# A change to a kernel

A Trainium2 kernel in Tile. Each change is traced through the code before it is run; then its result is given, and at the end why.

## The inputs

From the reference program:

~~~python
D_MODEL = 1024
BATCH = 1
SEQ = 512
DEPTH = 2
N_MIXERS = 2
D_FF = ((8 * D_MODEL // 3 + 127) // 128) * 128
HALF_STEP = 0.5
RMS_EPS = 1e-6
MASK_VALUE = -1e30
NSA_HEAD_DIM = 64
NSA_HEADS = D_MODEL // NSA_HEAD_DIM
NSA_KV_HEADS = NSA_HEADS // 4
NSA_GROUP = NSA_HEADS // NSA_KV_HEADS
CMP_BLOCK = 32
CMP_STRIDE = 16
CMP_HIDDEN = NSA_HEAD_DIM
SEL_BLOCK = 64
N_SELECT = 16
WINDOW = 512
Q_BLOCK = 32
FORCED_SCORE = 1e4
NSA_IN = NSA_HEADS * NSA_HEAD_DIM + 6 * NSA_KV_HEADS * NSA_HEAD_DIM + 3 * NSA_HEADS
RWKV_HEAD_DIM = 64
RWKV_HEADS = D_MODEL // RWKV_HEAD_DIM
DECAY_LORA = max(32, int(round(1.8 * D_MODEL ** 0.5 / 32)) * 32)
AAA_LORA = max(32, int(round(1.8 * D_MODEL ** 0.5 / 32)) * 32)
GATE_LORA = max(32, int(round(0.6 * D_MODEL ** 0.8 / 32)) * 32)
GN_EPS = 64e-5
RWKV_IN = 3 * D_MODEL + DECAY_LORA + AAA_LORA + GATE_LORA
kernel_name = 'hybrid_nsa_rwkv7_macaron_sandwich'
_first_inputs = setup_inputs
_narrow_inputs = setup_inputs
~~~

The reference program's inputs, by name, type and shape:

~~~text
x: float32 [1, 512, 1024]
ffn1_norm_pre: float32 [2, 1024]
ffn1_w_gu: float32 [2, 1024, 5632]
ffn1_w_down: float32 [2, 2816, 1024]
ffn1_norm_post: float32 [2, 1024]
mix_norm_pre: float32 [2, 1024]
nsa_w_in: float32 [1, 1024, 2608]
nsa_pe_k: float32 [1, 32, 64]
nsa_w_ck1: float32 [1, 32, 64, 64]
nsa_w_ck2: float32 [1, 64, 64]
nsa_pe_v: float32 [1, 32, 64]
nsa_w_cv1: float32 [1, 32, 64, 64]
nsa_w_cv2: float32 [1, 64, 64]
nsa_w_out: float32 [1, 1024, 1024]
rwkv_mu: float32 [1, 6, 1024]
rwkv_w_in: float32 [1, 1024, 3360]
rwkv_w0: float32 [1, 1024]
rwkv_w_w2: float32 [1, 64, 1024]
rwkv_a0: float32 [1, 1024]
rwkv_w_a2: float32 [1, 64, 1024]
rwkv_w_g2: float32 [1, 160, 1024]
rwkv_k_k: float32 [1, 1024]
rwkv_k_a: float32 [1, 1024]
rwkv_r_k: float32 [1, 16, 64]
rwkv_gn_w: float32 [1, 1024]
rwkv_gn_b: float32 [1, 1024]
rwkv_w_out: float32 [1, 1024, 1024]
mix_norm_post: float32 [2, 1024]
ffn2_norm_pre: float32 [2, 1024]
ffn2_w_gu: float32 [2, 1024, 5632]
ffn2_w_down: float32 [2, 2816, 1024]
ffn2_norm_post: float32 [2, 1024]
~~~

## The kernel

This version passes the check below. Parts that the changes do not touch are left out, as marked.

~~~python
import math
from itertools import chain
from contextlib import ExitStack
import numpy as np
import concourse.bass as bass
import concourse.tile as tile
from concourse import mybir
from concourse.masks import make_identity
F32 = mybir.dt.float32
F32R = mybir.dt.float32r
AF = mybir.ActivationFunctionType
OP = mybir.AluOpType
AX = mybir.AxisListType
PSUM = bass.MemoryType.PSUM
P = 128
S = 512
D = 1024
KT = D // P
FF = 2816
FT = FF // P
NB = S // P
CH = 1024
TAIL = 3
NRAW = 3
NW = 4
# ... lines 26 to 29 left out
C = 64
GN_EPS = 64e-5
# ... lines 32 to 40 left out
NSP = 9
NSQ = 5
NPT = 6
def weave(first, *others, every=1):
    for i, _ in enumerate(first):
        for g in others:
            if i % every == 0:
                next(g, None)
class Fill:
    def __init__(self, *gs):
        self.all = (i for g in gs for i in g)
# ... lines 52 to 56 left out
class Net:
    def __init__(self, ctx, tc, io):
        self.tc, self.nc, self.io = tc, tc.nc, io
        nc = self.nc
        self.const = ctx.enter_context(tc.tile_pool(name="const", bufs=1))
        self.act = ctx.enter_context(tc.tile_pool(name="act", bufs=1))
        self.ps = ctx.enter_context(tc.tile_pool(name="ps", bufs=4, space=PSUM))
        dram = ctx.enter_context(tc.tile_pool(name="park", bufs=1, space=bass.MemoryType.DRAM))
        self.hpark = dram.tile([S, D], F32, name="hpark")
        self.dram = dram
        self.ident = self.const.tile([P, P], F32, name="ident")
        self.mhalf = self.const.tile([P, 16], F32, name="mhalf")
        nc.vector.memset(self.mhalf, -0.5)
        self.wpool = ctx.enter_context(tc.tile_pool(name="wpool", bufs=1))
        self.chunk = 0
        self.stack = []
        self.turn = {}
        self.kinds = KINDS
        self.pins = {}
        self.first = []
    def cst(self, name):
        c0, n, rows = CONST[name]
# ... lines 79 to 83 left out
    def pop(self, n=1):
        for _ in range(n):
            self.stack.pop().__exit__(None, None, None)
# ... lines 87 to 104 left out
        self.slots = self.push("slots")
    def bank(self, kind="bank"):
        k = self.kinds[kind]
        i = self.turn.get(kind, 0)
        self.turn[kind] = i + 1
        tag = f"p{k[i % len(k)]}"
        return self.ps.tile([P, 512], F32, tag=tag, name=tag, bufs=1)
    def slot(self, dtype=F32, shape=(P, S)):
        return self.slots.tile(list(shape), dtype, tag="slot", name="slot", bufs=self.nslots)
    def small(self, shape, name, bufs=4, dtype=F32):
        return self.work.tile(list(shape), dtype, tag=name, name=name, bufs=bufs)
# ... lines 116 to 133 stand in the diff
            (eng or nc.vector).tensor_sub(lo, raw, hi.bitcast(F32))
        return raw, hi, lo
    def ahead(self, c0):
        c, self.chunk = self.chunk, c0
        for _ in range(4):
            raw = self.raw_weights()
            hi, lo = [[self.slot(F32R) for _ in range(2)] for _ in range(2)]
            for i in range(2):
                self.split(raw[:, S * i:S * i + S], hi[i], lo[i])
            self.first.append((raw, hi, lo))
        self.chunk = c
    def gain(self, name, i, tag):
        g = self.hpool.tile([P, D], F32, tag=tag, name=tag)
        self.nc.sync.dma_start(out=g, in_=self.io[name][i:i + 1, :].to_broadcast([P, D]))
# ... lines 148 to 155 stand in the diff
    def xn(self):
        return self.work.tile([P, D], F32, name="xn", bufs=4)
    def early_pair(self):
        t = self.xn().bitcast(F32R)
        return t[:, 0:S], t[:, S:2 * S]
    def junk(self):
        return self.small([P, 512], "junk", 1)
    def rstd(self, src, half=1.0):
        nc = self.nc
        ss = self.small([P, 2], "ss")
        for q in range(2):
            nc.scalar.activation(self.junk(), src[q], AF.Square, scale=1.0 / (half * math.sqrt(D)),
                                 accum_out=ss[:, q:q + 1])
        r = self.small([P, 2], "rstd")
        nc.vector.tensor_scalar(r[:, 0:1], ss[:, 0:1], ss[:, 1:2], 1e-6 / half ** 2, op0=OP.add, op1=OP.add)
        nc.gpsimd.tensor_tensor(r[:, 1:2], r[:, 0:1], self.mhalf[:, 0:1], op=OP.pow)
        return r[:, 1:2]
    def prenorm(self, b, g, alone=False):
        nc = self.nc
        lo, hi = [slice(q * 512, q * 512 + 512) for q in range(2)]
# ... lines 176 to 184 left out
    def by_feat(self, x, q, kind):
        t = self.bank(kind)
        for j in range(4):
            kt = q * 4 + j
            self.nc.tensor.transpose(t[:, j * P:(j + 1) * P], x[:, kt * P:(kt + 1) * P], self.ident)
        return t.rearrange("p (k c) -> p k c", k=4)
    def to_feat(self, b, x, xh, xl, kind=None):
        for q in range(2):
            tv = self.by_feat(x, q, kind or ("bank", "bank", "sc", "pt")[b])
            ks, tb = slice(q * 4, q * 4 + 4), slice(b * P, b * P + P)
# ... lines 195 to 205 left out
    def to_x(self, name, i, g=None):
        xh = self.act.tile([P, KT, S], F32R, name="xh")
        xl = self.act.tile([P, KT, S], F32R, name="xl")
        g = g or self.gain(name, i, "gpre")
        def after(b, alone=False):
            self.to_feat(b, self.prenorm(b, g, alone), xh, xl)
        return xh, xl, after
    def feat_tile(self, out, xh, xl, w=None, ts=slice(0, S)):
        raw, hi, lo = w or self.weights()
        part = lambda t, k: t[k // 4][:, P * (k % 4):P * (k % 4) + P] if isinstance(t, list) else t[:, P * k:P * k + P]
        for kt in range(KT):
# ... lines 217 to 223 left out
        pb = [self.bank() for _ in range(4)]
        for th in range(2):
# ... lines 226 to 228 left out
    def tok_proj(self, n, src, gpost, half, after, ahead=False):
# ... lines 230 to 292 left out
        sa, sb = self.xn(), self.xn()
        s1, s2, s3, s4 = sa[:, 512:1024], sa[:, 0:512], sb[:, 0:512], sb[:, 512:1024]
        ws = []
        def pair(src, n):
            hi = self.wpool.tile([P, CH], F32R, name="whi", bufs=NW)
# ... lines 298 to 308 left out
        def prod(bank, w, h, x, more=False):
# ... lines 310 to 312 left out
        A, B, E = [self.bank(k) for k in ("sa", "sb", "se")]
        p, q = [self.small([P, S], "sp", NSQ) for _ in range(2)]
        p1, p2, q1, q2 = p[:, 0:H], p[:, H:S], q[:, 0:H], q[:, H:S]
# ... lines 316 to 331 left out
    def ffn(self, xh, xl, gpost, after, ahead=False):
# ... lines 333 to 357 left out
    def nsa(self, xh, xl):
        nc, io = self.nc, self.io
# ... lines 360 to 391 left out
            cw[t] = [self.wpool.tile([P, CH], F32, tag="raw", name="raw", bufs=NRAW).rearrange("p (i c) -> p i c", i=16),
                     loc.tile([P, 16], F32, name=f"cpe{t}"), loc.tile([64, P], F32, name=f"cw2{t}")]
# ... lines 394 to 521 left out
        def turned(g):
            tp = self.bank()
            for b in range(NB):
                nc.tensor.transpose(tp[:, b * P:b * P + P], scs[g][:, b].rearrange("p u n -> p (u n)"), self.ident)
            pcts[g] = scs[g].rearrange("p b u n -> p (b u n)")
            nc.scalar.activation(pcts[g], tp, AF.Copy)
            yield
        def biases(g):
            for u in range(4):
                t = loc.tile([P, S], F32, name="bias", bufs=NBIAS)
# ... lines 532 to 581 left out
        def combine(g):
# ... lines 583 to 594 left out
            for j in range(2):
# ... lines 596 to 602 left out
                for br, dst in ((0, y), (1, o[:, 1, j])):
                    bc = self.bank("sc")
# ... lines 605 to 609 left out
        def steps(*gs):
            for g in gs:
                yield from g
# ... lines 613 to 620 left out
        self.kinds = NSA_KINDS
        bias, sums, ps, os = {}, {}, {}, {}
        fill = Fill(vproj(), gproj(), compressed(0), qproj(2), turned(0), qproj(3), compressed(1), kproj(1, 0), turned(1),
# ... lines 624 to 627 left out
        for r, (g, b, _, brs) in enumerate(rounds):
            ahead, m = iter(()), 0
            if r + 1 < len(rounds):
                f, c, items, _ = rounds[r + 1]
# ... lines 632 to 650 left out
        self.kinds = KINDS
        self.pop(2)
        return opair
    def to_u(self, name, i):
        u = self.act.tile([P, KT, S], F32, tag="xh", name="xh")
        g = self.gain(name, i, "gpre")
        def after(b):
            x = self.prenorm(b, g)
            for q in range(2):
                tv = self.by_feat(x, q, "bank" if b < 2 else ("sc", "pt")[b - 2])
                o = u[:, q * 4:q * 4 + 4, b * P:(b + 1) * P]
                if q or b < 2:
                    self.nc.scalar.activation(o, tv, AF.Copy)
                else:
                    self.nc.vector.tensor_copy(o, tv)
        return u, after
    def rwkv(self, u, layer):
        nc, io = self.nc, self.io
        KAPPA = math.exp(-0.5)
# ... lines 670 to 676 stand in the diff
        vp = self.push("rwkv")
        big = lambda: vp.tile([P, D], F32, tag="big", name="big", bufs=8)
        two = lambda: vp.tile([P, D], F32, tag="two", name="two", bufs=2)
        ab = lambda: vp.tile([P, 4 * D], F32, tag="ab", name="ab", bufs=4)
        tmp = lambda: vp.tile([P, S], F32, name="tmp", bufs=4)
        halves = lambda t: [t.bitcast(F32R)[:, S * i:S * i + S] for i in range(2)]
        self.xn = big
        self.junk = lambda: vp.tile([P, 512], F32, tag="tb", name="junk", bufs=2)
        prm = vp.tile([P, 19 * KT], F32, name="prm")
        nc.sync.dma_start(out=prm[:, 0:12 * KT], in_=io["rwkv_prm"])
        mu = lambda i, kt: prm[:, i * KT + kt:i * KT + kt + 1]
        omu = lambda i, kt: mu(13 + i, kt)
        par = lambda i, j: prm[:, (6 + i) * KT + j:(6 + i) * KT + j + 1]
        W0, A0, KK, KA, RK, GB, OKA = range(7)
        for d, s, n in ((6 + OKA, 6 + KA, 1), (13, 0, 6)):
            nc.vector.tensor_scalar(prm[:, d * KT:(d + n) * KT], prm[:, s * KT:(s + n) * KT], -1.0, 1.0,
# ... lines 693 to 701 stand in the diff
        nc.sync.dma_start(out=ind.rearrange("p k h -> p (k h)"), in_=self.cst("ind"))
        sel = vp.tile([64, CH], F32R, name="sel")
        st = big()
        nc.sync.dma_start(out=st[0:64], in_=self.cst("sel"))
        nc.gpsimd.tensor_copy(sel, st[0:64])
        keep = big()[:, 0:S]
        nc.vector.memset(keep, 1.0)
        nc.vector.memset(keep[:, 0:S:C], 0.0)
        vpark = self.dram.tile([S, D], F32, name="vpark")
        gpark = self.dram.tile([P + 32, S], F32, name="gpark")
# ... lines 712 to 714 left out
        pc = vp.tile([P, KT, NC], F32, name="pc")
        bonx = vp.tile([P, NC, KT, 2], F32, name="bonx")
        v3 = lambda t: t.rearrange("p (c t) -> p c t", t=C)
        turn = [0]
        def either():
            turn[0] += 1
            return nc.vector if turn[0] % 3 else nc.gpsimd
        def mix(i, kt, eng):
            t = big()
            h, l = halves(t)
            x = vp.tile([P, S], F32, tag="tb", name="tb", bufs=2)
            nc.scalar.activation(x, u[:, kt, :], AF.Copy, scale=omu(i, kt))
            nc.vector.scalar_tensor_tensor(x[:, 1:], u[:, kt, 0:S - 1], mu(i, kt), x[:, 1:], op0=OP.mult, op1=OP.add)
            nc.scalar.activation(h, x, AF.Copy)
            eng.tensor_sub(l, x, h.bitcast(F32))
            return h, l
        AB = [[ab().rearrange("p (j c t) -> p j c t", j=4, c=NC) for _ in range(2)] for _ in range(2)]
        sides = lambda j: [t[:, j % 4] for t in AB[j // 4]]
        def decay():
            self.chunk = base
            view = lambda t: t.rearrange("p (k c) -> p k c", k=KT)
            w = view(self.raw_weights())
            wm = [view(self.wpool.tile([P, CH], F32R, name="whi", bufs=NW).bitcast(F32)) for _ in range(2)]
            for r in range(2):
                for i, t in zip((16 + r, 3 + r), wm):
                    m = prm[:, i * KT:(i + 1) * KT].rearrange("p (k o) -> p k o", o=1).to_broadcast([P, KT, 64])
                    nc.vector.tensor_tensor(t[:, :, own[r]], w[:, :, own[r]], m, op=OP.mult)
            pb = self.bank()
            for th in range(2):
                t0 = HS * th
                for kt in range(KT):
                    nc.tensor.matmul(pb[:, t0:t0 + HS], wm[0][:, kt, :], u[:, kt, t0:t0 + HS],
                                     start=kt + th == 0, stop=False, skip_group_check=True)
                t1 = max(t0, 1)
                for kt in range(KT):
                    nc.tensor.matmul(pb[:, t1:t0 + HS], wm[1][:, kt, :], u[:, kt, t1 - 1:t0 + HS - 1],
                                     start=False, stop=th == 1 and kt == KT - 1, skip_group_check=True)
                yield
            xs = halves(big())
            t = tmp()
            nc.scalar.activation(t[0:64], pb[0:64], AF.Tanh)
            for r, src in enumerate((t[0:64], pb[64:128])):
                nc.scalar.activation(xs[r][own[r]], src, AF.Copy)
                nc.vector.tensor_sub(xs[r][own[1 - r]], src, xs[r][own[r]].bitcast(F32))
            self.chunk = base + 3
            w2 = [self.weights() for _ in range(2)]
            for j in range(KT):
                js = slice(j * P, j * P + P)
# ... lines 763 to 781 stand in the diff
            for n, r0, pb in zip((P, 32), (0, P), pbs):
# ... lines 783 to 793 stand in the diff
                em = v3(tmp())
                nc.scalar.activation(em, cum, AF.Exp, scale=kap[:, 0:1])
                nc.scalar.activation(A[:, :, C:], cum, AF.Exp, scale=kap[:, 1:2])
                nc.gpsimd.tensor_mul(A[:, :, 0:C], aa, em)
                nc.vector.tensor_scalar(aa, aa, par(KA, j), par(OKA, j), op0=OP.mult, op1=OP.add)
# ... lines 799 to 811 stand in the diff
                            xs[kt] = mix(i, kt, eng())
                        for n in range(4):
                            ns, ws = slice(P * n, P * n + P), slice(512 * kk + P * n, 512 * kk + P * n + P)
                            if i == 2:
# ... lines 816 to 862 stand in the diff
                    c = HC * th + q % HC
                    for e in range(2):
                        nc.tensor.matmul(gb[own[e], q, :], B[own[e], c, 0:C], A[own[e], c, 0:C], start=True, stop=True)
                gs = vp.tile([P, 2 * HC, C], F32, tag="tb", name="tb", bufs=2)
                nc.vector.tensor_tensor(gs, gb, mask, op=OP.mult)
                nc.sync.dma_start(out=md[th][8 * jp:8 * jp + 8].rearrange("q e s t -> (e s) q t"), in_=gs)
# ... lines 869 to 890 stand in the diff
                    t = vp.tile([P, 256], F32, name="tmpi")[:, 0:n * m].rearrange("p (i k) -> p i k", i=n)
                    nc.gpsimd.tensor_tensor(t, ms[:, j, j + 1:32].rearrange("p (i o) -> p i o", o=1).to_broadcast([P, n, m]),
# ... lines 893 to 911 stand in the diff
                    for i in range(16):
                        for e in range(2):
                            r1, r2 = slice(64 * e, 64 * e + 32), slice(64 * e + 32, 64 * e + 64)
                            q = 16 * h + i
                            if w == 0:
                                nc.tensor.matmul(zv[r2, i, :], mt[r1, i, 32:64], t11[r1, q, :], start=True, stop=True)
                            else:
                                nc.tensor.matmul(zv[r1, i, :], z[r2, q, :], mt[r2, i, 32:64], start=True, stop=True)
                    for e in range(2):
                        r1, r2 = slice(64 * e, 64 * e + 32), slice(64 * e + 32, 64 * e + 64)
                        if w == 0:
# ... lines 923 to 929 stand in the diff
        def bonus():
            bon = self.bank("bon")
            for j in range(KT):
                A, B = sides(j)
                pr = tmp()
                nc.vector.scalar_tensor_tensor(v3(pr), A[:, :, C:], par(RK, j), B[:, :, C:], op0=OP.mult, op1=OP.mult)
                for b in range(NB):
                    nc.tensor.matmul(bon[:, 16 * b + 2 * j:16 * b + 2 * j + 2], pr[:, b * P:b * P + P],
                                     ind[:, j, 2 * j:2 * j + 2], start=True, stop=True)
                yield
            for b in range(NB):
                for r in range(2):
                    nc.vector.tensor_copy(bonx[hi, 2 * b + r].rearrange("p k e -> p (k e)"),
                                          bon[64 * r:64 * r + 64, 16 * b:16 * b + 16])
            yield
        def value(g, b, acc):
            t = tmp()
            if b % 2:
                nc.vector.tensor_copy(t, acc)
# ... lines 949 to 1058 stand in the diff
            raw, wh, wl = self.weights()
            gh, gl = halves(big())
            t = tmp()
            nc.sync.dma_start(out=t, in_=gpark[0:P])
            self.split(t, gh, gl)
            raw = self.raw_weights()
            wr, gr, t = self.wpool.tile([P, CH], F32R, name="whi", bufs=NW), halves(big())[0], tmp()
            for i in range(3):
                nc.sync.dma_start(out=t[32 * i:32 * i + 32], in_=gpark[P:P + 32])
            for x, y, q in ((wr, raw, 2), (gr, t, 1)):
                qs = slice(32 * q, 32 * q + 32)
                nc.scalar.activation(x[0:96], y[0:96], AF.Copy)
                nc.vector.tensor_sub(x[qs], y[qs], x[qs].bitcast(F32))
            terms = ((wh, gh), (wh, gl), (wl, gh), (wr[0:96], gr[0:96]))
            for jp in range(4):
                if jp % 2 == 0:
                    prs = ab().bitcast(F32R).rearrange("p (i w t) -> p i w t", i=4, w=2)
                ys = [tmp() for _ in range(2)]
# ... lines 1077 to 1083 stand in the diff
                        nc.scalar.activation(v3(ys[e][:, HS * th:HS * th + HS]), tv[:, :, e, :], AF.Identity,
                                             bias=par(GB, 2 * jp + e))
                for e in range(2):
                    i = 2 * jp + e
                    gp = self.bank("fin")
                    for n, (w, x) in enumerate(terms):
                        nc.tensor.matmul(gp, w[:, i * P:i * P + P], x, start=n == 0, stop=n == 3)
                    nc.vector.tensor_mul(ys[e], ys[e], gp)
                    pairs[i] = [prs[:, i % 4, w, :] for w in range(2)]
                    self.split(ys[e], *pairs[i])
                yield
# ... lines 1095 to 1112 stand in the diff
            nc.sync.dma_start(out=g, in_=io[nm][layer:layer + 1, :].to_broadcast([P, D]))
            gains.append(g)
        hh = ab().rearrange("p (b d) -> p b d", b=NB)
        self.h = [hh[:, b] for b in range(NB)]
        for b in range(NB):
            nc.sync.dma_start(out=self.h[b], in_=self.hpark[b * P:b * P + P, :])
        fin = finish()
        off = base + 31
        acc = [self.bank("g") for _ in range(4)]
        for kp in range(KT // 2):
            next(fin, None)
            self.chunk = off + kp
            w = self.weights()
            for kk in range(2):
                kt = 2 * kp + kk
                for b in range(NB):
                    self.mm3(acc[b], [t[:, b * P:b * P + P] for t in pairs[kt]],
                             [t[:, 512 * kk:512 * kk + 512] for t in w[1:]], kt == 0, kt == KT - 1)
        weave(fin)
        self.chunk = off + 4
        ws = [self.weights() for _ in range(4)]
        xh, xl = [self.act.tile([P, KT, S], F32R, tag=t, name=t) for t in ("xh", "xl")]
        self.turn["fin"] = 0
        for b in range(NB):
            other = self.bank("fin")
            for kt in range(KT):
# ... lines 1139 to 1144 left out
        self.kinds = KINDS
# ... lines 1146 to 1156 left out
def pack_nsa(w_in):
    q = pack_cols(w_in, 0, 8)
    kc, vc, ks, _, kw, _ = [pack_cols(w_in, 1024 + 256 * i, 2) for i in range(6)]
# ... lines 1160 to 1169 left out
def _consts():
# ... lines 1171 to 1186 left out
    ind = (h == 2 * p + (i // 64)[:, :, None]).astype(f)
    parts["ind"] = ind.reshape(P, KT * 32)
    sel = np.zeros((P, KT, P), f)
# ... lines 1190 to 1199 left out
CONST = {}
# ... lines 1201 to 1209 left out
    w2 = np.stack([np.concatenate([w, w]) for w in (w_w2, w_a2)])
# ... lines 1211 to 1222 left out
        xh, xl, after = net.to_x("ffn1_norm_pre", 0, g)
# ... lines 1224 to 1302 left out
    io = {k: nc.dram_tensor(f"in_{k}", v.shape, mybir.dt.from_np(v.dtype), kind="ExternalInput").ap()
          for k, v in arrays.items()}
# ... lines 1305 to 1309 left out
~~~

## The check

Each version is built for the chip and then run in the instruction-level simulator with its race detector on. The run must end, and the outputs must be finite and agree with the reference within bounds. A version can fail by a data race, a semaphore race, a deadlock, NaN or inf, wrong values, a read of memory that it has not written, or a refusal by the build. The simulator fills memory that was never written with NaN and refuses most reads of bytes that still belong to an earlier tile. Tile gives a tile its slot at its first write; tiles of one tag take their slots in the order in which the code first writes them, while other ready work may be reordered; a deadlock over slots is found when the kernel is built. The race detector takes semaphore waits and drains, with what follows from them, as order. Queue order serves between TensorE's matmuls and transposes, except in the row-tile case below; on another engine it does not order a compute instruction's write after an earlier compute instruction's read, whatever the distance. It also counts as data races, when nothing orders them, two engines on one PSUM bank and 32-partition quadrant, reads included; two matmuls from different row tiles of one tiling mode into one bank and quadrant; and two Pool instructions in which different Q7 cores both read or both write the same 16 partitions, the cores being counted from each operand's start partition. A wait on an engine's compute instruction covers its earlier compute instructions. Most reads of SBUF or PSUM bytes last written under another tensor's name are refused, padding included.

## Change 1, to the kernel above

~~~diff
--- before.py
+++ after.py
@@ -116,18 +116,19 @@
     def raw_weights(self, raw=None):
         if raw is None:
             raw = self.wpool.tile([P, CH], F32, name="raw", bufs=NRAW)
-        self.nc.sync.dma_start(out=raw, in_=self.io["wpack"][self.chunk])
+        self.last_raw = self.nc.sync.dma_start(out=raw, in_=self.io["wpack"][self.chunk])
         self.chunk += 1
         return raw
-    def weights(self, eng=None, pins=()):
+    def weights(self, eng=None, pins=(), raw=None):
         nc = self.nc
-        raw = self.raw_weights()
+        if raw is None:
+            raw = self.raw_weights()
         hi = self.wpool.tile([P, CH], F32R, name="whi", bufs=NW)
         lo = self.wpool.tile([P, CH], F32R, name="wlo", bufs=NW)
         with ExitStack() as ctx:
             for a, _ in pins:
                 ctx.enter_context(self.tc.issue_after(a.ins))
-            nc.scalar.activation(hi, raw, AF.Copy)
+            self.last_hi = nc.scalar.activation(hi, raw, AF.Copy)
         with ExitStack() as ctx:
             for _, b in pins:
                 ctx.enter_context(self.tc.issue_after(b.ins))
@@ -148,8 +149,9 @@
         return g
     def mm3(self, out, lhs, rhs, start, stop, more=False):
         for i, (a, b) in enumerate(((0, 0), (0, 1), (1, 0))):
-            self.nc.tensor.matmul(out, lhs[a], rhs[b], start=start and i == 0, stop=stop and i == 2,
-                                  skip_group_check=more)
+            m = self.nc.tensor.matmul(out, lhs[a], rhs[b], start=start and i == 0, stop=stop and i == 2,
+                                      skip_group_check=more)
+        return m
     def split(self, src, hi, lo, eng=None):
         i = self.nc.scalar.activation(hi, src, AF.Copy)
         return i, (eng or self.nc.vector).tensor_sub(lo, src, hi.bitcast(F32))
@@ -670,7 +672,7 @@
         NC, HC, HS = S // C, S // C // 2, S // 2
         base = self.chunk
         self.kinds = {"bank": (0, 1, 2, 3, 4, 5), "low": (3, 4, 5, 6), "ot": (6, 7), "bon": (7,), "iv": (6, 7),
-                      "g": (0, 1, 2, 3), "yb": (4, 5), "sb": (6, 7), "fin": (4, 5, 6, 7)}
+                      "g": (0, 1), "tr": (2, 3), "y": (4, 5), "d": (6, 7), "fin": (4, 5, 6, 7)}
         self.kinds.update({f"f{b}": (b, 4 + b) for b in range(NB)})
         self.turn = {}
         self.open_work()
@@ -693,9 +695,6 @@
                                     op0=OP.mult, op1=OP.add)
         own = [slice(0, 64), slice(64, 128)]
         lo, hi = own
-        gnw = vp.tile([P, 512], F32, name="gnw")
-        for e in range(2):
-            nc.sync.dma_start(out=gnw[own[e], :], in_=io["rwkv_gnw"][e:e + 1, :].to_broadcast([64, 512]))
         tri = vp.tile([P, 2 * C], F32, name="tri")
         nc.sync.dma_start(out=tri, in_=self.cst("tri"))
         ind = vp.tile([P, KT, 32], F32, name="ind")
@@ -763,19 +762,20 @@
                 pw, pa = [self.bank("low") for _ in range(2)]
                 for r, out in enumerate((pw, pa)):
                     nc.tensor.matmul(out, w2[r][1][:, js], xs[r], start=True, stop=False)
-                    nc.tensor.matmul(out, w2[r][2][own[r], js], xs[r][own[r]], start=False, stop=True)
+                    nc.tensor.matmul(out, w2[r][2][:, js], xs[r], start=False, stop=True)
                 B = sides(j)[1]
                 nc.scalar.activation(cums[j], pw, AF.Sigmoid, bias=par(W0, j))
                 nc.scalar.activation(B[:, :, C:], v3(pa), AF.Sigmoid, bias=par(A0, j))
                 nc.vector.tensor_tensor_scan(cums[j], keep, cums[j], 0.0, OP.mult, OP.add)
                 yield
+        gx, gs = [], []
         def gate():
             self.chunk = base + 1
             part = lambda t, kt, n: t[:, kt * P:kt * P + n]
             ws = [self.weights() for _ in range(2)]
             pbs = [self.bank() for _ in range(2)]
             for kt in range(KT):
-                x = mix(5, kt, nc.gpsimd)
+                x = gx[kt]
                 for n, w, pb in zip((P, 32), ws, pbs):
                     self.mm3(pb[0:n], [part(t, kt, n) for t in w[1:]], x, kt == 0, kt == KT - 1)
                 yield
@@ -783,11 +783,15 @@
                 t = tmp()
                 nc.scalar.activation(t[0:n], pb[0:n], AF.Sigmoid)
                 nc.sync.dma_start(out=gpark[r0:r0 + n], in_=t[0:n])
+                gs.append(t[0:n, S - 1:S])
         def decays():
             kap = self.small([P, 2], "kap", 1)
             last = sides(KT - 1)[1][:, NC - 1, 2 * C - 1:]
             for i, k in enumerate((KAPPA, -KAPPA)):
                 nc.vector.tensor_scalar(kap[:, i:i + 1], last, 0.0, k, op0=OP.mult, op1=OP.add)
+                for g in gs:
+                    n = g.shape[0]
+                    nc.vector.scalar_tensor_tensor(kap[0:n, i:i + 1], g, 0.0, kap[0:n, i:i + 1], op0=OP.mult, op1=OP.add)
             for j in range(KT):
                 A, B = sides(j)
                 cum, aa = v3(cums[j]), B[:, :, C:]
@@ -799,13 +803,19 @@
                 nc.gpsimd.tensor_mul(aa, aa, em)
                 nc.gpsimd.tensor_copy(pc[:, j, :], A[:, :, 2 * C - 1])
                 yield
-        def dense(i, off, evict, eng, other=iter(())):
+        anchor, raws = {}, {}
+        def load(n):
+            if n not in raws:
+                self.chunk = base + n
+                raws[n] = self.raw_weights()
+            return raws.pop(n)
+        def dense(i, off, evict, eng, other=iter(()), done=None):
             xs = {}
             for g in range(2):
                 acc = [self.bank() for _ in range(4)]
                 for kp in range(KT // 2):
-                    self.chunk = base + off + 4 * g + kp
-                    w = self.weights()
+                    w = self.weights(raw=load(off + 4 * g + kp))
+                    anchor["act"], anchor["sp"] = self.last_hi, self.last_raw
                     for kk in range(2):
                         kt = 2 * kp + kk
                         if g == 0:
@@ -816,47 +826,49 @@
                                 lhs, rhs = [t[:, ns] for t in xs[kt]], [t[:, 512 * kk:512 * kk + 512] for t in w[1:]]
                             else:
                                 lhs, rhs = [t[:, ws] for t in w[1:]], xs[kt]
-                            self.mm3(acc[n], lhs, rhs, kt == 0, kt == KT - 1)
+                            anchor["pe"] = self.mm3(acc[n], lhs, rhs, kt == 0, kt == KT - 1)
                         next(other, None)
                         yield
                 for n in range(4):
                     evict(g, n, acc[n])
                     yield
-        n2 = []
+                if done:
+                    yield from done(g)
+        n2 = {}
         def key(g, n, acc):
             j = 4 * g + n
             A, B = sides(j)
-            if j == 0:
-                n2.append(self.bank("bon"))
+            if n == 0:
+                n2[g] = self.bank("bon")
             sq, kk = tmp(), v3(tmp())
             nc.scalar.activation(sq, acc, AF.Square, scale=par(KK, j))
             nc.scalar.activation(kk, v3(acc), AF.Copy, scale=par(KK, j))
             nc.vector.tensor_mul(B[:, :, C:], B[:, :, C:], v3(acc))
-            nc.tensor.matmul(n2[0][0:32, :], ind[:, j, :], sq, start=j == 0, stop=j == KT - 1)
+            nc.tensor.matmul(n2[g][0:32, :], ind[:, j, :], sq, start=n == 0, stop=n == 3)
             nc.gpsimd.tensor_mul(B[:, :, 0:C], kk, A[:, :, 0:C])
             nc.gpsimd.tensor_copy(A[:, :, 0:1], kk[:, :, 0:1])
             nc.vector.tensor_mul(A[:, :, 1:C], kk[:, :, 1:], A[:, :, C:2 * C - 1])
-        rinv = vp.tile([64, S], F32R, name="rinv")
-        def root():
-            t = tmp()[0:32]
-            nc.scalar.activation(t, n2[0][0:32, :], AF.Sqrt)
+        def root(g, ts=slice(0, S)):
+            t = tmp()[0:32, ts]
+            r = rinv[g][:, ts]
+            nc.scalar.activation(t, n2[g][0:32, ts], AF.Sqrt)
             nc.vector.tensor_scalar(t, t, 1e-12, None, op0=OP.max)
             nc.vector.reciprocal(t, t)
-            self.split(t, rinv[0:32], rinv[32:64])
-        def normalise(th):
-            cs = slice(HC * th, HC * th + HC)
-            for j in range(KT):
-                pb = self.bank("ot")[:, 0:HS]
-                nc.tensor.matmul(pb, sel[:, j * P:j * P + P], rinv[:, HS * th:HS * th + HS], start=True, stop=True)
+            self.split(t, r[0:32], r[32:64])
+        def normalise(g, c0, n):
+            cs, ts = slice(c0, c0 + n), slice(c0 * C, (c0 + n) * C)
+            for j in range(4 * g, 4 * g + 4):
+                pb = self.bank("ot")[:, 0:n * C]
+                nc.tensor.matmul(pb, sel[:, j * P:j * P + P], rinv[g][:, ts], start=True, stop=True)
                 A, B = sides(j)
-                nc.vector.tensor_mul(B[:, cs, 0:C], B[:, cs, 0:C], v3(pb))
-                nc.vector.tensor_mul(A[:, cs, 0:C], A[:, cs, 0:C], v3(pb))
+                for t in (B, A):
+                    nc.vector.tensor_mul(t[:, cs, 0:C], t[:, cs, 0:C], v3(pb))
                 yield
-        md = {}
-        def systems(th):
-            md[th] = self.dram.tile([32, 2, C, C], F32, name=f"md{th}")
+        md = [self.dram.tile([32, 2, C, C], F32, name=f"md{th}") for th in range(2)]
+        rinv = [vp.tile([64, S], F32R, name="rinv", bufs=2) for _ in range(2)]
+        def systems(g, th):
             mask = tri[:, 0:C].rearrange("p (o t) -> p o t", o=1).to_broadcast([P, 2 * HC, C])
-            for jp in range(KT // 2):
+            for jp in range(2 * g, 2 * g + 2):
                 gb = self.bank("ot").rearrange("p (q t) -> p q t", t=C)
                 for q in range(2 * HC):
                     A, B = sides(2 * jp + q // HC)
@@ -869,22 +881,23 @@
                 yield
         inv = [[wide[:, D * (2 * th + h):D * (2 * th + h) + D].rearrange("p (q t) -> p q t", t=C) for h in range(2)]
                for th in range(2)]
-        def invert(th):
-            td = self.dram.tile([2, P, 1024], F32, name=f"td{th}")
-            iv = lambda n: two().rearrange("p (q t) -> p q t", q=32)
-            hq = [slice(0, 16), slice(16, 32)]
-            ms = iv("ms")
-            for k in range(2):
-                ks = slice(32 * k, 32 * k + 32)
-                nc.sync.dma_start(out=ms[64 * k:64 * k + 64], in_=md[th][:, :, ks, ks].rearrange("q e s t -> (q e) s t"))
-            T = iv("T")
-            nc.gpsimd.memset(T, 0.0)
-            nc.gpsimd.memset(T.rearrange("p i k -> p (i k)")[:, 0:1024:33], 1.0)
+        iv = lambda: two().rearrange("p (q t) -> p q t", q=32)
+        hq = [slice(0, 16), slice(16, 32)]
+        Ts = {}
+        def corners(th):
             for h, mt in enumerate(inv[th]):
                 for e in range(2):
                     nc.sync.dma_start(out=mt[64 * e:64 * e + 32, :, 32:64],
                                       in_=md[th][hq[h], e, 0:32, 32:64].rearrange("q s t -> s q t"))
                     nc.gpsimd.memset(mt[64 * e + 32:64 * e + 64, :, 0:32], 0.0)
+        def blocks(th):
+            ms = iv()
+            for k in range(2):
+                ks = slice(32 * k, 32 * k + 32)
+                nc.sync.dma_start(out=ms[64 * k:64 * k + 64], in_=md[th][:, :, ks, ks].rearrange("q e s t -> (q e) s t"))
+            T = Ts[th] = iv()
+            nc.gpsimd.memset(T, 0.0)
+            nc.gpsimd.memset(T.rearrange("p i k -> p (i k)")[:, 0:1024:33], 1.0)
             for j in range(31):
                 n, m = 31 - j, j + 1
                 with self.tc.high_priority():
@@ -893,19 +906,27 @@
                                             T[:, j:j + 1, 0:m].to_broadcast([P, n, m]), op=OP.mult)
                     nc.gpsimd.tensor_tensor(T[:, j + 1:32, 0:m], T[:, j + 1:32, 0:m], t, op=OP.subtract)
                 yield
-            tt = iv("tt")
+        def whole(th):
+            with ExitStack() as ctx:
+                for i in anchor.values():
+                    ctx.enter_context(self.tc.issue_after(i.ins))
+                double(th)
+        def double(th):
+            td = self.dram.tile([2, P, 1024], F32, name=f"td{th}")
+            T = Ts[th]
+            tt = iv()
             nc.scalar.activation(tt, T.rearrange("p i k -> p k i"), AF.Copy)
             nc.sync.dma_start(out=td[1], in_=T.rearrange("p i k -> p (i k)"))
             nc.sync.dma_start(out=td[0], in_=tt.rearrange("p k i -> p (k i)"))
             tv = td.rearrange("w (b q e) (k i) -> w b e k q i", b=2, e=2, k=32)
-            t11 = iv("t11")
+            t11 = iv()
             for e in range(2):
                 nc.sync.dma_start(out=t11[64 * e:64 * e + 32], in_=tv[1, 0, e])
                 for h, mt in enumerate(inv[th]):
                     for k in range(2):
                         r0 = 64 * e + 32 * k
                         nc.sync.dma_start(out=mt[r0:r0 + 32, :, 32 * k:32 * k + 32], in_=tv[0, k, e, :, hq[h], :])
-            z = iv("z")
+            z = iv()
             for w in range(2):
                 for h, mt in enumerate(inv[th]):
                     zv = self.bank("iv").rearrange("p (q t) -> p q t", q=16)
@@ -923,7 +944,6 @@
                             nc.scalar.activation(z[r2, hq[h], :], zv[r2], AF.Copy)
                         else:
                             nc.scalar.activation(mt[r1, :, 32:64], zv[r1], AF.Copy, scale=-1.0)
-                    yield
         def receive(g, n, acc):
             A = sides(4 * g + n)[0]
             nc.vector.tensor_mul(A[:, :, C:], A[:, :, C:], v3(acc))
@@ -949,110 +969,139 @@
             else:
                 nc.scalar.activation(t, acc, AF.Copy)
             nc.sync.dma_start(out=vpark[b * P:b * P + P, 512 * g:512 * g + 512], in_=t)
-        St, yn, bv, lss = {}, {}, {}, {}
-        room = {}
-        def place(k, at, n):
-            return room[0][:, at + n * k:at + n * k + n]
-        def X(hf, c):
-            return place((2 * c + hf) % 4, 0, 512).rearrange("p (j e d) -> p j e d", j=4, e=2)
-        def quad(k, at):
-            return place(k, at, 256).rearrange("p (j d) -> p j d", j=4)
-        def load_step(hf, c):
+        NU, NX = 2 * NC, 6
+        heads = [(j, e) for j in range(4) for e in range(2)]
+        St, yn, bv, Gm, Tt, Y, Dn, rm, vr, vs = [{} for _ in range(10)]
+        mask = vp.tile([P, P], F32, name="mask")
+        nc.vector.tensor_copy(mask, tri)
+        nc.vector.memset(mask[lo, 0:C], 0.0)
+        quad = lambda t: t.rearrange("p (j d) -> p j d", j=4)
+        bc = lambda t: t.rearrange("p (j o) -> p j o", o=1).to_broadcast([P, 4, C])
+        def places():
+            t = self.act.tile([P, KT * S], F32, tag="xh", name="xh")
+            X = [t[:, 512 * i:512 * i + 512].rearrange("p (j e d) -> p j e d", j=4, e=2) for i in range(NX)]
+            nc.gpsimd.memset(t[lo, 0:512 * NX], 0.0)
+            t = t[:, 512 * NX:]
+            for h in range(2):
+                St[h], rm[h] = quad(t[:, 512 * h:512 * h + 256]), quad(t[:, 512 * h + 256:512 * h + 512])
+            more = [tmp() for _ in range(4)]
+            s1 = [quad(more[2][:, 256 * h:256 * h + 256]) for h in range(2)]
+            nc.sync.dma_start(out=more[3][0:64], in_=io["rwkv_gnw"][0:1, :].to_broadcast([64, 512]))
+            nc.sync.dma_start(out=more[3][64:128], in_=io["rwkv_gnw"][1:2, :].to_broadcast([64, 512]))
+            for h in range(2):
+                Y[h], Dn[h] = self.bank("y"), self.bank("d")
+            return X, s1, [quad(more[i // 2][:, 256 * (i % 2):256 * (i % 2) + 256]) for i in range(4)], more[3]
+        def products(u):
+            c, hf = divmod(u, 2)
             A, B = AB[hf]
-            la, lb = lss[hf, c] = [big().rearrange("p (n t) -> p n t", n=8) for _ in range(2)]
-            for e in range(2):
-                nc.sync.dma_start(out=la[lo, e:8:2, :], in_=A[own[e], :, c, :])
             gb = [self.bank("g") for _ in range(2)]
             for j in range(4):
                 for e in range(2):
                     nc.tensor.matmul(gb[e][:, j * P:j * P + P], B[own[e], j, c, :], A[own[e], j, c, :],
                                      start=True, stop=True)
-            mask = tri.rearrange("p (o t) -> p o t", o=1).to_broadcast([P, 4, P])
+            return gb
+        def masked(u, gb):
+            gm = Gm[u] = big().rearrange("p (e j t) -> p e j t", e=2, j=4)
             for e in range(2):
-                gv = gb[e].rearrange("p (j t) -> p j t", j=4)
-                nc.vector.tensor_tensor(la[hi, e:8:2, :], gv[hi], mask[hi], op=OP.mult)
-                nc.vector.tensor_tensor(lb[lo, 4:8, C * e:C * e + C], gv[lo, :, C:], mask[lo, :, C:], op=OP.mult)
-            tp = self.bank("g")
+                nc.vector.tensor_tensor(gm[:, e], gb[e].rearrange("p (j t) -> p j t", j=4),
+                                        mask.rearrange("p (o t) -> p o t", o=1).to_broadcast([P, 4, P]), op=OP.mult)
+        def turned(u):
+            c, hf = divmod(u, 2)
+            if hf == 0:
+                Tt[c] = big()
+            tp = self.bank("tr")
             for j in range(4):
-                nc.tensor.transpose(tp[:, j * P:j * P + P], B[:, j, c, :], self.ident)
-            nc.scalar.activation(lb[:, 0:4, :], tp.rearrange("p (j t) -> p j t", j=4), AF.Copy)
-        def open_step(hf, c):
-            x = X(hf, c)
-            if c == 0:
-                nc.gpsimd.memset(x[lo], 0.0)
-            nc.sync.dma_start(out=x[hi].rearrange("p j e d -> p (j e d)"),
+                nc.tensor.transpose(tp[:, j * P:j * P + P], AB[hf][1][:, j, c, :], self.ident)
+            nc.scalar.activation(Tt[c][:, 512 * hf:512 * hf + 512], tp, AF.Copy)
+        def given(u, x):
+            c, hf = divmod(u, 2)
+            out = quad(Dn[hf][:, 0:256])
+            for j, e in heads:
+                nc.tensor.matmul(out[own[e], j, :], Gm[u][:, e, j, 0:C], x[:, j, e, :], start=j == 0, stop=c == 0 and j == 3,
+                                 skip_group_check=True)
+        def cycle(u, X, s1, bvs, gw):
+            c, hf = divmod(u, 2)
+            now, old = 0 <= u < NU, 0 <= u - 1 < NU
+            lc, lh = divmod(u - 1, 2)
+            if old:
+                x = X[(u - 1) % NX]
+                sa = quad(Dn[lh][:, 256:512])
+                for j, e in heads:
+                    nc.tensor.matmul(sa[own[e], j, :], inv[lc // HC][lh][own[e], HC * j + lc % HC, :], rm[lh][own[e], j, :],
+                                     start=True, stop=True)
+                for e in range(2):
+                    nc.scalar.activation(x[lo, :, e, :], sa[own[e]], AF.Copy)
+            if now:
+                A = AB[hf][0]
+                if c:
+                    for i, out in ((0, quad(Dn[hf][:, 0:256])), (C, quad(Y[hf][:, 0:256]))):
+                        for j, e in heads:
+                            nc.tensor.matmul(out[own[e], j, :], A[own[e], j, c, i:i + C], St[hf][own[e], j, :],
+                                             start=i > 0 and j == 0, stop=i == 0 and j == 3, skip_group_check=True)
+                nc.scalar.activation(rm[hf], quad(Dn[hf][:, 0:256]), AF.Copy, scale=-1.0)
+            if old:
+                if lc < NC - 1:
+                    ds = quad(Dn[lh][:, 256:512])
+                    for j, e in heads:
+                        nc.tensor.matmul(ds[own[e], j, :], Tt[lc][:, 512 * lh + P * j + C * e:512 * lh + P * j + C * e + C],
+                                         x[:, j, e, :], start=True, stop=True)
+                y = quad(Y[lh][:, 0:256])
+                for j, e in heads:
+                    nc.tensor.matmul(y[own[e], j, :], Gm[u - 1][:, e, j, C:], x[:, j, e, :], start=lc == 0 and j == 0, stop=j == 3,
+                                     skip_group_check=True)
+                if lc < NC - 1:
+                    t = ds
+                    if lc:
+                        t = s1[lh]
+                        nc.vector.tensor_add(t, St[lh], ds)
+                    pcb = pc[:, 4 * lh:4 * lh + 4, lc:lc + 1].to_broadcast([P, 4, C])
+                    nc.vector.tensor_mul(St[lh], t, pcb)
+                sm = self.small([P, 4], "gs")
+                nc.vector.tensor_reduce(sm, y, axis=AX.X, op=OP.add)
+                nc.vector.tensor_scalar(sm, sm, -1.0 / C, None, op0=OP.mult)
+            if u + 1 < NU:
+                given(u + 1, X[(u + 1) % NX])
+                d, h = divmod(u + 1, 2)
+                bv[u + 1] = bvs[(u + 1) % 4]
+                for e in range(2):
+                    bx = bonx[hi, d, 4 * h:4 * h + 4, e:e + 1].to_broadcast([64, 4, C])
+                    nc.gpsimd.tensor_tensor(bv[u + 1][own[e]], X[(u + 1) % NX][hi, :, e, :], bx, op=OP.mult)
+            k = u - 2
+            if 0 <= k < NU:
+                vr[k] = self.small([P, 4], "gv")
+                for j in range(4):
+                    nc.scalar.activation(self.small([P, C], "gsq", 2), yn[k][:, j, :], AF.Square, accum_out=vr[k][:, j:j + 1])
+                nc.vector.tensor_scalar(vr[k], vr[k], 1.0 / C, GN_EPS, op0=OP.mult, op1=OP.add)
+                vs[k] = self.small([P, 4], "gr")
+                nc.gpsimd.tensor_tensor(vs[k], vr[k], self.mhalf[:, 0:4], op=OP.pow)
+            k = u - 3
+            if 0 <= k < NU:
+                nc.vector.tensor_tensor(yn[k], yn[k], bc(vs[k]), op=OP.mult)
+                nc.vector.tensor_tensor(yn[k], yn[k], gw.rearrange("p (k d) -> p k d", k=KT)[:, 4 * (k % 2):4 * (k % 2) + 4, :],
+                                        op=OP.mult)
+                nc.gpsimd.tensor_tensor(yn[k], yn[k], bv[k], op=OP.add)
+            if u + 2 < NU:
+                turned(u + 2)
+                masked(u + 2, products(u + 2))
+            if old:
+                th, cl = divmod(lc, HC)
+                if cl == 0:
+                    yt[th, lh] = (two if th else big)().rearrange("p (c j d) -> p c j d", c=HC, j=4)
+                yn[u - 1] = yt[th, lh][:, cl]
+                for j in range(4):
+                    nc.scalar.activation(yn[u - 1][:, j, :], y[:, j, :], AF.Identity, bias=sm[:, j:j + 1])
+        yt = {}
+        def fetch(u, X):
+            c, hf = divmod(u, 2)
+            nc.sync.dma_start(out=X[u % NX][hi].rearrange("p j e d -> p (j e d)"),
                               in_=vpark[c * C:c * C + C, hf * 512:hf * 512 + 512])
-            bv[hf, c] = quad((2 * c + hf) % 4, 2048)
-            for e in range(2):
-                bx = bonx[hi, c, 4 * hf:4 * hf + 4, e:e + 1].to_broadcast([64, 4, C])
-                nc.gpsimd.tensor_tensor(bv[hf, c][own[e]], x[hi, :, e, :], bx, op=OP.mult)
-        def step(hf, c):
-            th, cl = divmod(c, HC)
-            heads = [(j, e) for j in range(4) for e in range(2)]
-            x = X(hf, c)
-            la, lb = lss[hf, c]
-            yb = self.bank("yb")[:, 0:256].rearrange("p (j d) -> p j d", j=4)
-            sb = self.bank("sb").rearrange("p (w j d) -> p w j d", w=2, j=4)
-            sa, ds = sb[:, 0], sb[:, 1]
-            for j, e in heads:
-                nc.tensor.matmul(ds[own[e], j, :], la[:, 2 * j + e, 0:C], x[:, j, e, :], start=True, stop=True)
-            rhs = quad(hf, 3072)
-            nc.scalar.activation(rhs, ds, AF.Copy, scale=-1.0)
-            for j, e in heads:
-                nc.tensor.matmul(yb[own[e], j, :], la[:, 2 * j + e, C:], x[:, j, e, :], start=j == 0, stop=False)
-            for j, e in heads:
-                nc.tensor.matmul(sa[own[e], j, :], inv[th][hf][own[e], HC * j + cl, :], rhs[own[e], j, :],
-                                 start=True, stop=True)
-            for e in range(2):
-                nc.scalar.activation(x[lo, :, e, :], sa[own[e]], AF.Copy)
-            if c < NC - 1:
-                for j, e in heads:
-                    nc.tensor.matmul(ds[own[e], j, :], lb[:, j, C * e:C * e + C], x[:, j, e, :], start=True, stop=True)
-                pcb = pc[:, 4 * hf:4 * hf + 4, c:c + 1].to_broadcast([P, 4, C])
-                xn = X(hf, c + 1)
-                s1 = quad(hf, 3584)
-                t = ds
-                if c:
-                    nc.vector.tensor_add(s1, s1, ds)
-                    t = s1
-                for e in range(2):
-                    nc.vector.tensor_mul(xn[lo, :, e, :], t[own[e]], pcb[own[e]])
-                (nc.gpsimd if c else nc.vector).tensor_mul(s1, t, pcb)
-            for j, e in heads:
-                nc.tensor.matmul(yb[own[e], j, :], lb[lo, 4 + j, C * e:C * e + C], x[lo, j, e, :], start=False, stop=j == 3)
-            if cl == 0:
-                yn[th, hf] = (two if th else big)().rearrange("p (c j d) -> p c j d", c=HC, j=4)
-            nc.scalar.activation(yn[th, hf][:, cl], yb, AF.Copy)
-        def norm(hf, c):
-            th, cl = divmod(c, HC)
-            bc = lambda t: t.rearrange("p (j o) -> p j o", o=1).to_broadcast([P, 4, C])
-            yc = yn[th, hf][:, cl]
-            sm = self.small([P, 4], "gs")
-            nc.vector.tensor_reduce(sm, yc, axis=AX.X, op=OP.add)
-            nc.vector.tensor_scalar(sm, sm, -1.0 / C, None, op0=OP.mult)
-            nc.vector.tensor_tensor(yc, yc, bc(sm), op=OP.add)
-            sq = self.small([P, 4, C], "gsq", 1)
-            nc.scalar.activation(sq, yc, AF.Square)
-            vr = self.small([P, 4], "gv")
-            nc.vector.tensor_reduce(vr, sq, axis=AX.X, op=OP.add)
-            nc.vector.tensor_scalar(vr, vr, 1.0 / C, GN_EPS, op0=OP.mult, op1=OP.add)
-            rs = self.small([P, 4], "gr")
-            nc.gpsimd.tensor_tensor(rs, vr, self.mhalf[:, 0:4], op=OP.pow)
-            nc.vector.tensor_tensor(yc, yc, bc(rs), op=OP.mult)
-            nc.vector.tensor_tensor(yc, yc, gnw.rearrange("p (k d) -> p k d", k=KT)[:, 4 * hf:4 * hf + 4, :], op=OP.mult)
-            nc.gpsimd.tensor_tensor(yc, yc, bv[hf, c], op=OP.add)
-        def run():
-            for c in range(NC):
-                for hf in range(2):
-                    load_step(hf, c)
-                    open_step(hf, c)
-                with self.tc.high_priority():
-                    for hf in range(2):
-                        step(hf, c)
-                        if c:
-                            norm(hf, c - 1)
-            for hf in range(2):
-                norm(hf, NC - 1)
+        def run(X, s1, bvs, gw):
+            E = mybir.EngineType
+            with self.tc.manual_schedule(engines={E.PE, E.DVE, E.Activation, E.Pool}):
+                for u in range(-1, NU + 3):
+                    if u >= 1 and u + NX - 1 < NU:
+                        fetch(u + NX - 1, X)
+                    cycle(u, X, s1, bvs, gw)
         pairs = {}
         def finish():
             self.chunk = base + 29
@@ -1077,7 +1126,7 @@
                 for th in range(2):
                     tp = self.bank("fin")
                     for c in range(HC):
-                        yv = yn[th, jp // 2][:, c, 2 * (jp % 2):2 * (jp % 2) + 2, :]
+                        yv = yt[th, jp // 2][:, c, 2 * (jp % 2):2 * (jp % 2) + 2, :]
                         nc.tensor.transpose(tp[:, c * P:c * P + P], yv.rearrange("p j d -> p (j d)"), self.ident)
                     tv = tp.rearrange("p (c e t) -> p c e t", c=HC, e=2)
                     for e in range(2):
@@ -1095,18 +1144,38 @@
         def steps(*gs):
             for g in gs:
                 yield from g
-        weave(decay())
-        weave(gate())
-        weave(steps(dense(1, 5, key, either, decays())))
-        root()
-        weave(steps(normalise(0), systems(0)))
+        low = decay()
+        next(low)
+        gx.extend(mix(5, kt, nc.vector) for kt in range(KT))
+        weave(low, gate())
         vec = lambda: nc.vector
-        fill = steps(normalise(1), systems(1), dense(0, 13, receive, vec), bonus(), dense(2, 21, value, vec))
-        weave(invert(0), fill)
-        weave(invert(1), fill)
+        def heads_of(g):
+            if g == 0:
+                root(0)
+                yield from normalise(0, 0, NC)
+                yield from steps(systems(0, 0), systems(0, 1))
+        weave(steps(dense(1, 5, key, vec, decays(), heads_of)))
+        for th in range(2):
+            root(1, slice(HS * th, HS * th + HS))
+            weave(normalise(1, HC * th, HC))
+            weave(systems(1, th))
+            corners(th)
+        weave(blocks(0), dense(0, 13, receive, vec))
+        weave(bonus())
+        fill = dense(2, 21, value, vec)
+        for _ in range(9):
+            next(fill)
+        whole(0)
+        weave(blocks(1), fill)
         weave(fill)
-        room[0] = self.act.tile([P, KT * S], F32, tag="xh", name="xh")
-        run()
+        X, *places = places()
+        for u in range(NX):
+            fetch(u, X)
+        for u in range(2):
+            turned(u)
+            masked(u, products(u))
+        whole(1)
+        run(X, *places)
         gains = []
         for nm in ("mix_norm_post", "ffn2_norm_pre"):
             g = big()
~~~

### Trace

1. The hunks, in order.
 - `raw_weights`/`weights`: handles `last_raw` and `last_hi` are kept, and a caller may pass `raw`.
 - `mm3`: returns its last matmul.
 - `self.kinds` in `rwkv`: "g" goes from (0, 1, 2, 3) to (0, 1). "tr" (2, 3), "y" (4, 5) and "d" (6, 7) are new, while "yb" and "sb" go.
 - `gnw` tile removed.
 - `decay`: the low-weight matmul takes all 128 rows.
 - `gate`: reads `gx[kt]` and keeps views in `gs`. `decays` folds these into `kap`.
 - `dense`: gains `load`, `anchor` and `done`.
 - `key`/`root`/`normalise`/`systems`: split by group g, with two "bon" banks in turn and two `rinv` tiles.
 - `invert`: split into `corners`, `blocks`, `whole` and `double`, on tag "two" (bufs 2).
 - The recurrence is rewritten as `products`, `masked`, `turned`, `given` and `cycle` under `manual_schedule`.
 - `finish`: reads `yt`.
 - The driver is rewritten up to `gains`. The projection after it is unchanged.

2. `decay`: `w2[r][2][:, js]` against `xs[r]`. Rows own[r] hold the high part of the source and rows own[1-r] its low part. Both halves are written by `activation` and `tensor_sub` before the matmul. The added term is low weight times low source, provided both row halves of w2 hold the same matrix; `np.concatenate([w, w])` gives that. It closes.

3. `gx.extend(mix(5, kt, nc.vector) for kt in range(KT))`: eight "big" tiles while `keep` is also "big", bufs=8. Does the ninth block forever? `keep` lives until the last scan, so gx7 lacks a slot. gx0 is freed by the gate's kt=0 matmuls, which need the gate's weights and banks 1 and 2. The "whi" slots are two for `wm` and two for the gate, four in all. None of these needs gx7, and ready work may pass it. `xs` in `decay` then takes the next freed slot. This closes.

4. `decays`: `gs` holds views with n = 128 and 32. `scalar_tensor_tensor` multiplies the view by 0.0. Is kap zeroed? op0 is mult and op1 is add: g*0.0 + kap. The value stays, and the sigmoid is finite. It closes.

5. `key`: n2[g] starts at n == 0 and stops at n == 3 over four j. `ind[:, j, :]` fills 32 output rows, with zero rows for heads outside the group. For those, `root` gives max(0, 1e-12), whose reciprocal is 1e12, finite. `sel` picks only head rows of j in 4g..4g+3, so the other rows are multiplied by zero. It closes.

6. `blocks`/`double`: tag "two" order is ms, T, tt, t11, z per th. tt reuses the slot of ms, dead after the 31 steps. t11 takes the slot of T after the td writes, z takes that of tt. ms for th=1 then takes t11's slot once z no longer needs it. It closes without a cycle.

7. Recurrence, PSUM bits. Cycle u = 1: `sa` with start=True clears bits in Dn[0], cols 256 on, and also in its first half. Is an open sum lost there? `rm[0]` was read in cycle 0, and `given(2)` restarts Dn[0] only later in cycle 1. In cycle 2 `sa` goes to Dn[1], whose sum rm[1] was read in cycle 1, and the state term then adds to Dn[0] with its bits set. A middle cycle u = 8 follows the same parity. At the last, u + 1 < NU stops `given`. For c > 0, Y[hf] opens at i = C, j = 0 per e, and e uses other quadrants. This closes.

8. x[lo] in `given` may hold an old `sa` from six units earlier. `mask[lo, 0:C]` is zero, so Gm there is a finite zero. At first use `memset(t[lo, 0:512 * NX])` wrote it. For X[hi], `fetch` writes slots 0 to 5 first, then u + 5 at cycle u into the slot of u - 1. The slot's last reader is in cycle u, written after the fetch in code! At u = 1, `fetch(6)` writes X[0][hi], while cycle 1 reads X[0] in `ds` and `y` as unit 0.

9. Correction to test in step 8: u + NX - 1 = 6 at u = 1, slot 6 % 6 = 0, and cycle 1 has old unit u - 1 = 0 at X[0]. `y` multiplies Gm[0] rows of hi by x[hi], the v rows. After an overwrite in code order, Tile would order these reads after the DMA, so y for unit 0 would use v of unit 6. SP is outside the listed engines, but dependencies follow code order. Is it real? `for u in range(-1, NU + 3)`: `if u >= 1 and u + NX - 1 < NU: fetch(u + NX - 1, X)` precedes `cycle(u, ...)`, and `x = X[(u - 1) % NX]` is then read. That suggests wrong values for units 0 to 9, found only by running the kernel.

10. Projection after `finish`: `acc = [self.bank("g") for _ in range(4)]`. `bank` takes `tag = f"p{k[i % len(k)]}"` with bufs=1. "g" is now (0, 1). `products` draws two per unit, so the turn is even: the tags are p0, p1, p0, p1. Before, four distinct banks came out. acc[2] shares the single slot of acc[0], and acc[3] that of acc[1].

11. Can acc[2] ever start? Its first matmul (kt = 0) needs p0 free, hence every access of acc[0] done, its eviction included. The scheduler may pull acc[0]'s eight kt ahead, as kp = 0..3 take four "whi" slots (NW = 4) once `fin` drops its two. But each of these four is also read for acc[2] and acc[3], so none is freed. `ws = [self.weights() for _ in range(4)]` needs "whi" slots after them in tag order, and `other = self.bank("fin")` for b = 0 depends on ws. The lines that read acc[b] (1139 to 1144) are left out. They stand in or after the loop that fills `other`, and the norm for b = 1 takes its `xn` and `junk` tiles in code order after those of b = 0 that need `other`, so acc[1], for which acc[3] waits, is not released before `other` exists.

12. The cycle is then: acc[3] waits for acc[1]'s release, that waits for `other`, that for ws, ws for the whi slots, and these for acc[3]'s matmuls. Were acc[1]'s eviction independent of `other`, the slots could turn over.

13. Remaining places. "big" in the run: three Gm, two Tt and two yt make seven of eight. The four `tmp` of `places` are held through the run and no `tmp` is asked for inside it. `rwkv_gnw` is written to more[3] before its reads. These close.

14. Ranking. The slot cycle at `acc` is met when the kernel is built, before any value is computed, and holds on any schedule. The X overwrite of step 9 would show only in the simulator. The forecast is therefore that the build finds a deadlock over PSUM slots p0/p1 and the whi slots.

Verdict before the run: it deadlocks (chance of passing: 3 in 100).

### Result

The version deadlocked.

~~~text
DeadlockException: Deadlock detected!
Tile p1_18903 (needed by I-18975, InstMatmult from kernel.py::152) is waiting for a slot of tag 'p1' (without tag= or offset=, a tile's tag is its name) of pool 'ps' (bufs=1); all of that tag's slots are held by p1_18901.
Tile whi_19179 (needed by I-19181, InstActivation from kernel.py::131) is waiting for a slot of tag 'whi' (without tag= or offset=, a tile's tag is its name) of pool 'wpool' (bufs=4); all of that tag's slots are held by whi_18962, whi_19024, whi_19087, whi_19149.
Tile raw_19195 (needed by I-19196, InstDMACopy from kernel.py::119) is waiting for a slot of tag 'raw' (without tag= or offset=, a tile's tag is its name) of pool 'wpool' (bufs=3); all of that tag's slots are held by raw_19177, raw_19183, raw_19189.
If the tiles on a line above must be live at the same time, raise bufs= for their tag or give some of them another tag.
  line 1375, in kernel: with tile.TileContext(nc, schedule_with_timeline_sim=True) as tc:
~~~

## Trying a fix

Steps 10 to 12 found it: `p1_18903` is `acc[3]`, `p1_18901` is `acc[1]`; the four `whi` holders serve the `kp` loop, and `whi_19179` and `raw_19195` belong to `ws`. The projection needs its own four-bank kind. Step 9's fetch and the equally premature `bvs` write also need reordering.

~~~diff
--- before.py
+++ after.py
@@ -673,5 +673,6 @@
         base = self.chunk
         self.kinds = {"bank": (0, 1, 2, 3, 4, 5), "low": (3, 4, 5, 6), "ot": (6, 7), "bon": (7,), "iv": (6, 7),
-                      "g": (0, 1), "tr": (2, 3), "y": (4, 5), "d": (6, 7), "fin": (4, 5, 6, 7)}
+                      "g": (0, 1), "tr": (2, 3), "y": (4, 5), "d": (6, 7), "fin": (4, 5, 6, 7),
+                      "acc": (0, 1, 2, 3)}
         self.kinds.update({f"f{b}": (b, 4 + b) for b in range(NB)})
         self.turn = {}
@@ -1060,4 +1061,10 @@
                 nc.vector.tensor_reduce(sm, y, axis=AX.X, op=OP.add)
                 nc.vector.tensor_scalar(sm, sm, -1.0 / C, None, op0=OP.mult)
+            k = u - 3
+            if 0 <= k < NU:
+                nc.vector.tensor_tensor(yn[k], yn[k], bc(vs[k]), op=OP.mult)
+                nc.vector.tensor_tensor(yn[k], yn[k], gw.rearrange("p (k d) -> p k d", k=KT)[:, 4 * (k % 2):4 * (k % 2) + 4, :],
+                                        op=OP.mult)
+                nc.gpsimd.tensor_tensor(yn[k], yn[k], bv[k], op=OP.add)
             if u + 1 < NU:
                 given(u + 1, X[(u + 1) % NX])
@@ -1075,10 +1082,4 @@
                 vs[k] = self.small([P, 4], "gr")
                 nc.gpsimd.tensor_tensor(vs[k], vr[k], self.mhalf[:, 0:4], op=OP.pow)
-            k = u - 3
-            if 0 <= k < NU:
-                nc.vector.tensor_tensor(yn[k], yn[k], bc(vs[k]), op=OP.mult)
-                nc.vector.tensor_tensor(yn[k], yn[k], gw.rearrange("p (k d) -> p k d", k=KT)[:, 4 * (k % 2):4 * (k % 2) + 4, :],
-                                        op=OP.mult)
-                nc.gpsimd.tensor_tensor(yn[k], yn[k], bv[k], op=OP.add)
             if u + 2 < NU:
                 turned(u + 2)
@@ -1100,7 +1101,7 @@
             with self.tc.manual_schedule(engines={E.PE, E.DVE, E.Activation, E.Pool}):
                 for u in range(-1, NU + 3):
+                    cycle(u, X, s1, bvs, gw)
                     if u >= 1 and u + NX - 1 < NU:
                         fetch(u + NX - 1, X)
-                    cycle(u, X, s1, bvs, gw)
         pairs = {}
         def finish():
@@ -1188,5 +1189,5 @@
         fin = finish()
         off = base + 31
-        acc = [self.bank("g") for _ in range(4)]
+        acc = [self.bank("acc") for _ in range(4)]
         for kp in range(KT // 2):
             next(fin, None)
~~~

Four accumulators take p0 to p3, apart from "fin", as before the change. Unit u + 5 is fetched after unit u - 1's last read and still before cycle u + 4. With four `bvs` places, unit u + 1 reuses the place of u - 3, so adding that bonus first keeps it. No tile is added. The remaining risk is a race or wrong value in the rewritten recurrence, which no run has yet reached. Chance of passing: 74 in 100.

The patched version passed the check.

The run confirms that the build now orders the instructions and that the outputs agree with the reference; nothing ran on a chip. The patch cures the fault and keeps the change: only the projection leaves "g". The moved fetch and bonus add were never tested alone, so the run does not prove each of them needed. At u = -1 `turned(u + 2)` and `products(u + 2)` still repeat unit 1, which is redundant.

## Why change 1 failed

Tiles that are live together need separate slots, and `bank` gives each tag `bufs=1`. Before the change `"g"` listed four banks, so four accumulators met the rule.

The reorderings follow a second rule: a place is refilled in code only after its last read, since Tile orders accesses by code order. In `bvs`, `given`'s branch at cycle u writes place (u + 1) % 4, which is that of unit u - 3, whose `bv[k]` was added later in that cycle.

On a chip. The build stops while the instructions are being ordered, so no program exists and nothing reaches a chip.

The trace in hindsight. The trace's forecast of a deadlock was right. Steps 10 to 12 decided it: two banks for four live accumulators, with the whi slots in the cycle.

The claim in steps 11 and 12 that an accumulator outlives `other` and `ws` rests on left-out lines. The message's whi and raw waits fit it. The message names p1 only; it shows no wait for p0. Step 1 counts two "bon" banks, but that kind lists bank 7 alone: `n2[0]` and `n2[1]` are two tiles that take its one slot in turn. The slip does not touch the forecast.

Step 9 named a second fault: `fetch(u + NX - 1, X)` ahead of `cycle`, which overwrites the v rows of units 0 to 9. The recount holds: u runs from 1 to 10 and the unit overwritten is u - 1. The trace passed over the same slip in `bvs`, where the bonus of units 0 to 11 is overwritten before it is added, for u from 3 to 14. The build stopped before either could show as wrong values; the patched version has neither.

To carry over. When a change narrows the bank list of a kind, look up every later `bank(kind)` call and count how many of its tiles must be live at once against the distinct tags, especially where each tag has `bufs=1`. For places reused by index, check that each refill stands after the last read in the code.
